# A change to a kernel

A Trainium2 kernel in Tile. Each change is traced through the code before it is run; then its result is given, and at the end why.

## The inputs

From the reference program:

~~~python
D_MODEL = 2048
BATCH = 1
SEQ = 256
DEPTH = 1
CHUNK = 64
N_HEADS_M = 4
HEAD_DIM_M = 256
D_M = N_HEADS_M * HEAD_DIM_M
N_HEADS_SB = 8
HEAD_DIM_SB = 128
D_SB = N_HEADS_SB * HEAD_DIM_SB
CONV_W = 4
D_FF = 5632
D_PLE = 256
Q_BLOCK = 128
ALPHA = (2.0 * DEPTH) ** 0.25
BETA = (8.0 * DEPTH) ** -0.25
LN_EPS = 1e-5
NEG_BIG = -1e30
F_BIAS_LO = 3.0
F_BIAS_HI = 6.0
IN_COLS = 4 * D_M + 2 * N_HEADS_M + 3 * D_SB + 2 * D_MODEL
kernel_name = "hybrid_mlstm_stickbreaking_macaron_deepnorm"
_drawn_inputs = setup_inputs
def setup_inputs(seed: int = 0) -> dict:
    key = jax.random.key(seed)
    ks = jax.random.split(key, 24)
    f32 = jnp.float32
    def nrm(k, shape, scale):
        return jax.random.normal(k, shape, f32) * scale
    col_scale = jnp.concatenate([
        jnp.ones((2 * D_M,), f32), jnp.full((D_M,), BETA, f32),
        jnp.ones((D_M + 2 * N_HEADS_M + 2 * D_SB,), f32), jnp.full((D_SB,), BETA, f32),
        jnp.ones((2 * D_MODEL,), f32)])
    f_bias = jnp.linspace(F_BIAS_LO, F_BIAS_HI, N_HEADS_M, dtype=f32)
    b_gates_m = jnp.concatenate([nrm(ks[5], (DEPTH, N_HEADS_M), 0.1),
                                 f_bias[None, :] + nrm(ks[6], (DEPTH, N_HEADS_M), 0.1)], axis=-1)
    return {
        "x": nrm(ks[0], (BATCH, SEQ, D_MODEL), 1.0),
        "p": nrm(ks[1], (DEPTH, BATCH, SEQ, D_PLE), 1.0),
        "ffn1_w1": nrm(ks[2], (DEPTH, D_MODEL, D_FF), D_MODEL ** -0.5),
        "ffn1_w3": nrm(ks[3], (DEPTH, D_MODEL, D_FF), D_MODEL ** -0.5),
        "ffn1_w2": nrm(ks[4], (DEPTH, D_FF, D_MODEL), BETA * D_FF ** -0.5),
        "ln1_g": 1.0 + nrm(ks[7], (DEPTH, D_MODEL), 0.02),
        "ln1_b": nrm(ks[8], (DEPTH, D_MODEL), 0.02),
        "w_in": nrm(ks[9], (DEPTH, D_MODEL, IN_COLS), D_MODEL ** -0.5) * col_scale,
        "b_gates_m": b_gates_m,
        "conv_m": nrm(ks[10], (DEPTH, CONV_W, 2 * D_M), CONV_W ** -0.5),
        "norm_m": 1.0 + nrm(ks[11], (DEPTH, D_M), 0.02),
        "w_up_m": nrm(ks[12], (DEPTH, D_M, D_MODEL), BETA * D_M ** -0.5),
        "w_up_sb": nrm(ks[13], (DEPTH, D_SB, D_MODEL), BETA * D_SB ** -0.5),
        "w_out": nrm(ks[14], (DEPTH, D_MODEL, D_MODEL), BETA * D_MODEL ** -0.5),
        "ln2_g": 1.0 + nrm(ks[15], (DEPTH, D_MODEL), 0.02),
        "ln2_b": nrm(ks[16], (DEPTH, D_MODEL), 0.02),
        "ffn2_w1": nrm(ks[17], (DEPTH, D_MODEL, D_FF), D_MODEL ** -0.5),
        "ffn2_w3": nrm(ks[18], (DEPTH, D_MODEL, D_FF), D_MODEL ** -0.5),
        "ffn2_w2": nrm(ks[19], (DEPTH, D_FF, D_MODEL), BETA * D_FF ** -0.5),
        "ln3_g": 1.0 + nrm(ks[20], (DEPTH, D_MODEL), 0.02),
        "ln3_b": nrm(ks[21], (DEPTH, D_MODEL), 0.02),
        "w_ple_gate": nrm(ks[22], (DEPTH, D_MODEL, D_MODEL), D_MODEL ** -0.5),
        "w_ple_proj": nrm(ks[23], (DEPTH, D_PLE, D_MODEL), D_PLE ** -0.5),
    }
def setup_inputs(seed=0):
    import zlib
    import numpy as np
    out = dict(_drawn_inputs(seed))
    spreads = {}
    factors = {'ln1_g': 3.088,
     'ln1_b': 2.885,
     'norm_m': 8.0,
     'ln2_g': 3.022,
     'ln2_b': 3.196,
     'ln3_g': 3.201,
     'ln3_b': 3.073}
    for name, (base, spread) in spreads.items():
        noise = np.random.default_rng([zlib.crc32(name.encode()), seed]).standard_normal(out[name].shape)
        drawn = base * np.exp(spread * noise) if base else spread * noise
        out[name] = jnp.asarray(drawn.astype(out[name].dtype))
    for name, factor in factors.items():
        out[name] = (out[name] * factor).astype(out[name].dtype)
    return out
~~~

## The kernel

This version passes the check below. Parts that the changes do not touch are left out, as marked.

~~~python
import heapq
from contextlib import ExitStack
import concourse.bass as bass
import concourse.tile as tile
from concourse import mybir
from concourse._compat import with_exitstack
F32 = mybir.dt.float32
F32R = mybir.dt.float32r
ACT = mybir.ActivationFunctionType
ALU = mybir.AluOpType
P = 128
S = 256
TT = S // P
D = 2048
FF = 5632
HM, DM = 4, 256
HS, DS = 8, 128
PLE = 256
ALPHA = 2.0 ** 0.25
EPS = 1e-5
COL = 512
RAW_BUFS = 8
SPLIT_BUFS = 6
TEMP_BUFS = 8
BIG_BUFS = 22
PSUM_BUFS = 8
SKEW = 6
WARM = 5
WARM2 = 2
EXTRA = (-6, -3, -2)
ON_POOL = (-6, -2, 3, 8)
DELAY = {
    "form": 2.0, "ln_turn": 5.0, "ln_step": 1.7, "h": 3.0, "mt": 3.2,
    "sbt": 4.6, "g0": 3.0, "g1": 4.0, "g2": 12.0, "cv0": 1.0, "cv1": 3.5, "cv2": 1.3,
    "m0": 3.0, "m1": 0.6, "m2": 0.6, "m3": 4.6, "m4": 4.6, "s0": 6.6, "s1": 6.7, "s2": 5.0,
}
class Sched:
    def __init__(self):
        self.now = 0.0
        self.heap = []
        self.count = 0
    def spawn(self, gen, delay=0.0):
        self.count += 1
        heapq.heappush(self.heap, (self.now + delay, self.count, gen))
    def step(self):
        due, _, gen = heapq.heappop(self.heap)
        try:
            delay = next(gen)
        except StopIteration:
            return
        self.count += 1
        heapq.heappush(self.heap, (max(due, self.now) + delay, self.count, gen))
    def run(self):
        while self.heap and self.heap[0][0] <= self.now + 1e-9:
            self.step()
    def until(self, ready):
        while not ready():
            assert self.heap, "nothing left to run"
            self.step()
class ActT:
    def __init__(self, alloc, forms=None):
        self.alloc = alloc
        self.forms = forms
        self.tiles = {}
        self.left = {}
    def get(self, c, tt):
        if (c, tt) not in self.tiles:
            self.tiles[c, tt] = self.alloc()
            self.left[c, tt] = 4
        return self.tiles[c, tt]
    def mark(self, c, tt, n):
        self.left[c, tt] -= n
    def ready(self, c, tt):
        return self.left.get((c, tt)) == 0
class Raw:
    def __init__(self, src, cols):
        self.src, self.cols, self.tile = src, cols, None
class Weight:
    def __init__(self, raw, loads, frees, make=None):
        self.raw, self.loads, self.frees, self.make = raw, loads, frees, make
        self.cols, self.uses, self.index, self.made = raw.cols, 0, None, False
class Unit:
    def __init__(self, tile, tt, acc, act, chunk, sub, start, stop, done):
        self.tile, self.cols, self.tt, self.acc = tile, tile.cols, tt, acc
        self.act, self.chunk, self.sub = act, chunk, sub
        self.start, self.stop, self.done = start, stop, done
        tile.uses += 1
class Boundary:
    pass
def weave(main, side):
    n = sum(isinstance(u, Unit) for u in main)
    out, at, seen = [], 0, 0
    for u in main:
        out.append(u)
        if isinstance(u, Unit):
            seen += 1
            while at < len(side) and at * n < seen * len(side):
                out.append(side[at])
                at += 1
    return out
def flat(pairs):
    return [u for p in pairs for u in p]
def skewed(pairs):
    return [p[0] for p in pairs] + [p[1] for p in pairs]
@with_exitstack
def kernel_body(
    ctx: ExitStack,
    tc: tile.TileContext,
    x, p, ffn1_w1, ffn1_w3, ffn1_w2, ln1_g, ln1_b, w_in, b_gates_m, conv_m, norm_m,
    w_up_m, w_up_sb, w_out, ln2_g, ln2_b, ffn2_w1, ffn2_w3, ffn2_w2, ln3_g, ln3_b,
    w_ple_gate, w_ple_proj, out,
):
    nc = tc.nc
    x, out = x[0], out[0]
    p = p[0, 0]
    w_in, w_out, w_up_m, w_up_sb = w_in[0], w_out[0], w_up_m[0], w_up_sb[0]
    consts = ctx.enter_context(tc.tile_pool(name="consts", bufs=1))
    res_pool = ctx.enter_context(tc.tile_pool(name="res", bufs=1))
    raw_pool = ctx.enter_context(tc.tile_pool(name="raw", bufs=RAW_BUFS))
    split_pool = ctx.enter_context(tc.tile_pool(name="split", bufs=SPLIT_BUFS))
    big_pool = ctx.enter_context(tc.tile_pool(name="big", bufs=BIG_BUFS))
    temp_pool = ctx.enter_context(tc.tile_pool(name="temp", bufs=TEMP_BUFS))
    small = ctx.enter_context(tc.tile_pool(name="small", bufs=4))
    ps_pool = ctx.enter_context(tc.tile_pool(name="ps", bufs=PSUM_BUFS, space=bass.MemoryType.PSUM))
    ctx.enter_context(tc.manual_schedule())
    sched = Sched()
    temps = [0]
    def temp():
        sched.until(lambda: temps[0] < TEMP_BUFS)
        temps[0] += 1
        return temp_pool.tile([P, COL], F32, name="temp", tag="temp")
    def drop(n=1):
        temps[0] -= n
    def misc(shape):
        return ps_pool.tile(shape, F32, name="ms", tag="ps")
    def big(shape=(P, 1024)):
        return big_pool.tile(list(shape), F32, name="big", tag="big")
    def act_tile():
        return big_pool.tile([P, 2, 4, P], F32R, name="actT", tag="big")
    tables = {ACT.Silu: "silu_and_others", ACT.Sigmoid: "sigmoid_and_others", ACT.Sqrt: "sqrt_and_others",
              ACT.Exp: "natural_log_exp_and_others", ACT.Ln: "natural_log_exp_and_others"}
    table = [None]
    def use_table(func):
        if func in tables and tables[func] != table[0]:
            table[0] = tables[func]
            nc.scalar.preload_act_table_set(table[0])
    def activate(out, in_, func, **kw):
        use_table(func)
        nc.scalar.activation(out, in_, func, **kw)
    ones = consts.tile([P, P], F32, name="ones")
    nc.vector.memset(ones[:], 1.0)
    ident = consts.tile([P, P], F32, name="ident")
    nc.gpsimd.affine_select(ident[:], ones[:], pattern=[[-1, P]], compare_op=ALU.is_equal,
                            fill=0.0, base=0, channel_multiplier=1)
    eps = consts.tile([P, 1], F32, name="eps")
    nc.vector.memset(eps[:], EPS)
    xres = [res_pool.tile([P, D], F32, name=f"xres{t}") for t in range(TT)]
    def load_x(c, t):
        cs = slice(c * COL, (c + 1) * COL)
        nc.sync.dma_start(out=xres[t][:, cs], in_=x[t * P:(t + 1) * P, cs])
    tri = consts.tile([P, P], F32, name="tri")
    nc.gpsimd.affine_select(tri[:], ones[:], pattern=[[-1, P]], compare_op=ALU.is_ge,
                            fill=0.0, base=0, channel_multiplier=1)
    sel = consts.tile([HM, HM, P], F32, name="sel")
    nc.vector.memset(sel[:], 1.0)
    nc.gpsimd.affine_select(sel[:], sel[:], pattern=[[-1, HM], [0, P]], compare_op=ALU.is_equal,
                            fill=0.0, base=0, channel_multiplier=1)
    def split_psum(hi, lo, ps):
        nc.scalar.copy(hi, ps)
        nc.vector.tensor_tensor(out=lo, in0=ps, in1=hi, op=ALU.subtract)
    def transposed(src, act, c, t):
        ps = misc([P, 4, P])
        for k in range(4):
            nc.tensor.transpose(ps[:, k], src[:, k * P:(k + 1) * P], ident[:])
        dst = act.get(c, t)
        split_psum(dst[:, 0], dst[:, 1], ps[:])
        act.mark(c, t, 4)
        if act.forms and all(act.ready(c, h) for h in range(TT)):
            sched.spawn(form_turn(act, c), DELAY["form"])
    def form_turn(act, c):
        a = [temp() for _ in range(TT)]
        for t in range(TT):
            src = act.tiles[c, t]
            nc.vector.tensor_tensor(out=a[t].rearrange("q (k s) -> q k s", s=P), in0=src[:, 0], in1=src[:, 1],
                                    op=ALU.add)
        s12, s34 = temp(), temp()
        l, r = slice(0, 2 * P), slice(2 * P, 4 * P)
        for dst, in0, in1, op in ((s12[:, l], a[1][:, l], a[1][:, r], ALU.add),
                                  (s12[:, r], s12[:, l], a[0][:, l], ALU.subtract),
                                  (s34[:, l], a[0][:, l], a[1][:, l], ALU.subtract),
                                  (s34[:, r], a[0][:, r], s12[:, r], ALU.subtract)):
            nc.vector.tensor_tensor(out=dst, in0=in0, in1=in1, op=op)
        drop(2)
        yield 0.0
        for h, src in enumerate((s12, s34)):
            dst = act.forms.get(c, h)
            split_psum(dst[:, 0], dst[:, 1], src.rearrange("q (k s) -> q k s", s=P))
            drop()
            act.forms.mark(c, h, 4)
    def rows_of(w, r, col0, cols):
        return Raw(w[r:r + 2 * P, col0:col0 + cols].rearrange("(k p) c -> p k c", p=P), cols)
    def plain(raw):
        return Weight(raw, [raw], [raw])
    def group(w, row0, rows, col0, cols, act, done, act0=0):
        n = rows // (2 * P)
        accs = [{} for _ in range(TT)]
        pairs = []
        for i in range(n):
            tile = plain(rows_of(w, row0 + 2 * P * i, col0, cols))
            pairs.append([Unit(tile, t, accs[t], act, act0 + i // 2, 2 * (i % 2),
                               i == 0, i == n - 1, done) for t in range(TT)])
        return pairs
    def seven(wa, wb, rows, col0, cols, act, done):
        n = rows // (4 * P)
        accs = {m: {} for m in range(1, 8)}
        def unit(m, i, tile, src, half, sub):
            return Unit(tile, half, accs[m], src, i, sub, i == 0, i == n - 1, lambda ps, t, m=m: done(m, ps))
        def minus(out, a, b):
            def make():
                nc.vector.tensor_tensor(out=out.tile[:, :, :cols], in0=a.tile[:, :, :cols], in1=b.tile[:, :, :cols],
                                        op=ALU.subtract)
            return make
        units = []
        for m, sub in ((1, 0), (2, 2)):
            for i in range(n):
                units.append(unit(m, i, plain(rows_of(wa, (4 * i + sub) * P, col0, cols)), act, 0, sub))
        for i in range(n):
            b11, b12, b22, b21 = (rows_of(w, (4 * i + sub) * P, col0, cols)
                                  for w, sub in ((wa, 0), (wb, 0), (wb, 2), (wa, 2)))
            units += [
                unit(5, i, Weight(b11, [b11, b12], [], minus(b11, b12, b11)), act.forms, 0, 0),
                unit(7, i, Weight(b12, [b22], [b12], minus(b12, b22, b12)), act.forms, 1, 0),
                unit(6, i, Weight(b11, [], [], minus(b11, b22, b11)), act.forms, 0, 2),
                unit(4, i, Weight(b21, [b21], [b11, b21], minus(b21, b11, b21)), act, 1, 2),
                unit(3, i, Weight(b22, [], [b22]), act.forms, 1, 2),
            ]
        return units
    program = []
    def boundary():
        program.append(Boundary())
    class Norm:
        def __init__(self, g, b, act, after):
            self.g_in, self.b_in, self.act, self.after = g, b, act, after
            self.stats, self.half = {}, {}
        def load(self):
            use_table(ACT.Sqrt)
            self.g, self.b = [big(), big()], [big(), big()]
            for k in range(2):
                ks = slice(k * 1024, (k + 1) * 1024)
                nc.sync.dma_start(out=self.g[k][:], in_=self.g_in[ks].partition_broadcast(P))
                nc.sync.dma_start(out=self.b[k][:], in_=self.b_in[ks].partition_broadcast(P))
        def chunk(self, t, c):
            if t not in self.stats:
                self.stats[t] = small.tile([P, 4, 6], F32, name="stats", tag="stats")
            nc.vector.bn_stats(out=self.stats[t][:, c], in_=xres[t][:, c * COL:(c + 1) * COL])
            if c == 3:
                sched.spawn(self.finish(t))
        def finish(self, t):
            mv = small.tile([P, 2], F32, name="mv", tag="mv")
            nc.vector.bn_aggr(out=mv[:], in_=self.stats[t][:])
            rstd = small.tile([P, 1], F32, name="rstd", tag="rstd")
            activate(rstd[:], mv[:, 1:2], ACT.Sqrt, bias=eps[:, 0:1])
            nc.vector.reciprocal(out=rstd[:], in_=rstd[:])
            for c in range(4):
# ... lines 265 to 268 left out
                nc.vector.tensor_tensor(out=xs, in0=xs, in1=self.g[c // 2][:, gs], op=ALU.mult)
                nc.gpsimd.tensor_tensor(out=xs, in0=xs, in1=self.b[c // 2][:, gs], op=ALU.add)
                sched.spawn(self.turn(t, c), DELAY["ln_turn"])
                yield DELAY["ln_step"]
        def turn(self, t, c):
            xs = xres[t][:, c * COL:(c + 1) * COL]
            transposed(xs, self.act, c, t)
            if self.after:
                self.after(xs)
            return
            yield
    def scaled(xs):
        nc.gpsimd.tensor_scalar(out=xs, in0=xs, scalar1=ALPHA, scalar2=None, op0=ALU.mult)
    def ffn(w1, w3, w2, act, norm, skew=True):
        n = FF // COL
        hT = ActT(act_tile)
        def turn(src, c, t):
            transposed(src, hT, c, t)
            drop()
            return
            yield
        def up(c):
            s = {}
            def gate(ps, t):
                s[t] = temp()
                activate(s[t][:], ps, ACT.Silu)
            def hidden(ps, t):
                nc.vector.tensor_tensor(out=s[t][:], in0=ps, in1=s[t][:], op=ALU.mult)
                sched.spawn(turn(s[t], c, t), DELAY["h"] + 2.0 * t)
            return group(w1, 0, D, c * COL, COL, act, gate), group(w3, 0, D, c * COL, COL, act, hidden)
        def up7(c):
            r, held = {}, {}
            def both(out, a, b, op):
                nc.vector.tensor_tensor(out=out, in0=a, in1=b, op=op)
            def done(m, ps):
                held[m] = ps
                if m == 1:
                    r["u"] = temp()
                    nc.scalar.copy(r["u"][:], ps)
                elif m == 2:
                    r["g0"] = temp()
                    both(r["g0"][:], ps, r["u"][:], ALU.add)
                    activate(r["g0"][:], r["g0"][:], ACT.Silu)
                elif m == 6:
                    u, v, z = r["u"], temp(), temp()
                    both(u[:], ps, u[:], ALU.add)
                    both(v[:], held[5], u[:], ALU.add)
                    both(u[:], held[7], u[:], ALU.add)
                    both(z[:], held[5], u[:], ALU.add)
                    r["v"], r["z"] = v, z
                elif m == 4:
                    u, z = r["u"], r["z"]
                    both(u[:], u[:], ps, ALU.subtract)
                    activate(u[:], u[:], ACT.Silu)
                elif m == 3:
                    u, v, z = r["u"], r["v"], r["z"]
                    both(v[:], ps, v[:], ALU.add)
                    both(v[:], v[:], r["g0"][:], ALU.mult)
                    both(z[:], z[:], u[:], ALU.mult)
                    drop(2)
                    sched.spawn(turn(v, c, 0), DELAY["h"])
                    sched.spawn(turn(z, c, 1), DELAY["h"] + 2.0)
            return seven(w1, w3, D, c * COL, COL, act, done)
        def down(c, m):
            pairs = []
            for g in range(D // COL):
                def add(ps, t, g=g):
                    xs = xres[t][:, g * COL:(g + 1) * COL]
                    nc.vector.scalar_tensor_tensor(out=xs, in0=ps, scalar=0.5, in1=xs,
                                                   op0=ALU.mult, op1=ALU.add)
                    if c + m == n:
                        norm.chunk(t, g)
                pairs += group(w2, c * COL, m * COL, g * COL, COL, hT, add, c)
            return pairs
        gate, hidden = up(0)
        program.extend((skewed(gate[:SKEW]) if skew else flat(gate[:SKEW])) + flat(gate[SKEW:]))
        gate2, hidden2 = up(2)
        program.extend(weave(flat(hidden + gate2 + down(0, 1) + hidden2), up7(1)))
        for c in range(4, n - 1, 2):
            gate, hidden = up(c)
            program.extend(weave(flat(gate + down(c - 3, 2) + hidden), up7(c - 1)))
        gate, hidden = up(n - 1)
        mid = down(n - 4, 2)
        program.extend(weave(flat(gate + hidden + mid[:12]), up7(n - 2)))
        program.append(norm.load)
        program.extend(flat(mid[12:] + down(n - 2, 1)))
        tail = down(n - 1, 1)
        program.extend(flat(tail[:-SKEW]) + skewed(tail[-SKEW:]))
        boundary()
    xT = ActT(act_tile, ActT(act_tile))
    def start(c, t):
        xs = xres[t][:, c * COL:(c + 1) * COL]
        transposed(xs, xT, c, t)
        scaled(xs)
        return
        yield
    x1T = ActT(act_tile)
    norm1 = Norm(ln1_g[0], ln1_b[0], x1T, None)
    ffn(ffn1_w1[0], ffn1_w3[0], ffn1_w2[0], xT, norm1, skew=False)
    st = {}
    flags = set()
    def mixer_setup():
        raw = temp()
        nc.sync.dma_start(out=raw[0:64, 0:P], in_=conv_m[0].rearrange("j (b q) -> (j b) q", q=P))
        st["cw"] = small.tile([P, 64], F32, name="cw", bufs=1)
        st["bi"] = small.tile([HM, 1], F32, name="bi", bufs=1)
        st["bf"] = small.tile([HM, 1], F32, name="bf", bufs=1)
        bg = b_gates_m[0].rearrange("(a h) -> a h", h=HM)
        nc.sync.dma_start(out=st["bi"][:], in_=bg[0].rearrange("(h o) -> h o", o=1))
        nc.sync.dma_start(out=st["bf"][:], in_=bg[1].rearrange("(h o) -> h o", o=1))
        def later():
            yield 4.0
            ps = misc([P, 64])
            nc.tensor.transpose(ps[:], raw[0:64, 0:P], ident[0:64, 0:64])
            nc.vector.tensor_copy(out=st["cw"][:], in_=ps[:])
            drop()
            flags.add("cw")
        sched.spawn(later())
    def wait(*names):
        while not all(f in flags for f in names):
            yield 0.6
    sq0 = 2 * DM * HM + 2 * DM * HM + 2 * HM
    def sb_columns(ps, t, first, count):
        for which in range(3):
# ... lines 393 to 397 left out
            if which == 2:
                if (name, t) not in st:
                    st[name, t] = big()
                cs = slice((lo - 16) * DS, (hi - 16) * DS)
                nc.scalar.copy(st[name, t][:, cs], src)
                flags.update((name, t, h - 16) for h in range(lo, hi))
            else:
                stage = temp()
                nc.scalar.copy(stage[:, :(hi - lo) * DS], src)
                sched.spawn(sb_turn(name, t, stage, lo - 8 * which, hi - lo), DELAY["sbt"])
    def sb_turn(name, t, stage, h0, n):
        ps = misc([P, 4, P])
# ... lines 410 to 420 left out
        flags.update((name, t, h) for h in range(h0, h0 + n))
# ... lines 422 to 424 left out
    def gates_done(ps, t):
        stage_g[t] = small.tile([P, 2 * HM], F32, name="gst", tag="gst", bufs=2)
        nc.scalar.copy(stage_g[t][:], ps[:, 0:2 * HM])
        sb_columns(ps[:, 2 * HM:], t, 0, 2)
        if t == TT - 1:
            sched.spawn(gates(), DELAY["g0"])
    def gates():
        ps = misc([HM, 2, S])
# ... lines 433 to 442 left out
        activate(sp, sp, ACT.Ln, bias=ones[0:HM, 0:1])
        yield DELAY["g1"]
        nc.vector.scalar_tensor_tensor(out=zf, in0=zf, scalar=0.0, in1=sp, op0=ALU.min, op1=ALU.subtract)
        nc.vector.tensor_tensor_scan(out=sp, data0=ones[0:HM, 0:1].broadcast_to([HM, S]), data1=zf,
                                     initial=0.0, op0=ALU.mult, op1=ALU.add)
        nc.vector.tensor_tensor(out=ig, in0=ig, in1=sp, op=ALU.subtract)
# ... lines 449 to 451 left out
        st["M"] = zf
        yield DELAY["g2"]
        ps = misc([P, 2, TT, HM])
        for k, src in enumerate((ig, sp)):
            for t in range(TT):
                nc.tensor.transpose(ps[:, k, t], src[:, t * P:(t + 1) * P], ident[0:HM, 0:HM])
        st["a"] = small.tile([P, TT, HM], F32, name="aT", bufs=1)
        st["em"] = small.tile([P, TT, HM], F32, name="em", bufs=1)
# ... lines 460 to 462 left out
    def qk_done(which, g):
        stage = {}
        def done(ps, t):
            stage[t] = temp()
            nc.scalar.copy(stage[t][:], ps)
            if t == TT - 1:
                sched.spawn(conv(which, g, stage), DELAY["cv0"])
        return done
    def conv(which, g, stage):
        yield from wait("cw")
        for e in range(2):
            h = 2 * g + e
            ps = misc([P, 2, S])
            for k in range(2):
                for t in range(TT):
                    nc.tensor.transpose(ps[:, k, t * P:(t + 1) * P],
                                        stage[t][:, (2 * e + k) * P:(2 * e + k + 1) * P], ident[:])
            if ("qk", h) not in st:
                st["qk", h] = big_pool.tile([P, 2, 2, S], F32, name="qk", tag="big")
            acc = temp().rearrange("q (k s) -> q k s", s=S)
            for k in range(2):
                b = 8 * which + 2 * h + k
                w = lambda j: st["cw"][:, j * 16 + b:j * 16 + b + 1]
                activate(acc[:, k], ps[:, k], ACT.Copy, scale=w(3))
                for j in range(3):
                    d = 3 - j
                    nc.vector.scalar_tensor_tensor(out=acc[:, k, d:], in0=ps[:, k, :S - d], scalar=w(j),
                                                   in1=acc[:, k, d:], op0=ALU.mult, op1=ALU.add)
            yield DELAY["cv1"]
            activate(st["qk", h][:, which], acc[:], ACT.Silu)
            drop()
            flags.add(("qk", which, h))
            yield DELAY["cv2"]
        drop(2)
    def v_done(g):
        def done(ps, t):
            if ("v", t) not in st:
                st["v", t] = big((P, HM, DM + 1))
                nc.vector.memset(st["v", t][:, :, DM:], 1.0)
            nc.scalar.copy(st["v", t][:, 2 * g:2 * g + 2, 0:DM], ps.rearrange("q (h d) -> q h d", d=DM))
            flags.add(("v", t, g))
        return done
    def load_norm_m():
        st["nm"] = big()
        nc.sync.dma_start(out=st["nm"][:], in_=norm_m[0].partition_broadcast(P))
    def mo_done(g):
        def done(ps, t):
            if ("mo", t) not in st:
                st["mo", t] = big()
            cs = slice(g * COL, (g + 1) * COL)
            activate(st["mo", t][:, cs], ps, ACT.Sigmoid)
            nc.gpsimd.tensor_tensor(out=st["mo", t][:, cs], in0=st["mo", t][:, cs],
                                    in1=st["nm"][:, cs], op=ALU.mult)
            flags.add(("mo", t, g))
        return done
    ymT, ysbT = ActT(act_tile), ActT(act_tile)
    def diag(tl):
        return tl[:, 0:512].rearrange("q (a s) -> q a s", s=S)[:, :, 0:P]
    def mlstm(h):
        yield from wait("gates", ("qk", 0, h), ("qk", 1, h), ("v", 0, h // 2), ("v", 1, h // 2))
        d = temp()
        ps = misc([P, S])
        nc.tensor.matmul(ps[:], sel[:, h], st["M"], start=True, stop=True)
        for s in range(2):
            activate(d[:, 256 * s:256 + P * s], ps[:, P * s:], ACT.Exp, scale=-1.0,
                                 bias=st["a"][:, s, h:h + 1])
        nc.gpsimd.affine_select(diag(d), diag(d), pattern=[[0, 2], [1, P]], compare_op=ALU.is_ge,
                                fill=0.0, base=0, channel_multiplier=-1)
        yield DELAY["m0"]
        q, k = st["qk", h][:, 0], st["qk", h][:, 1]
        ps = misc([P, 3 * P])
        for s in range(2):
            for b in range(2):
                nc.tensor.matmul(ps[:, 256 * s:256 + P * s], k[:, b, s * P:(s + 1) * P], q[:, b, s * P:],
                                 start=(b == 0), stop=(b == 1))
        nc.vector.scalar_tensor_tensor(out=d[:, 0:3 * P], in0=ps[:], scalar=DM ** -0.5, in1=d[:, 0:3 * P],
                                       op0=ALU.mult, op1=ALU.mult)
        yield DELAY["m1"]
        mv = small.tile([P, TT, 2], F32, name="hmv", tag="hmv")
        r = small.tile([P, TT], F32, name="hr", tag="hr")
        hs = temp().rearrange("q (t e) -> q t e", t=TT)
        for t in range(TT):
            ps = misc([P, DM + 1])
            for s in range(t + 1):
                off = s * 256 + (t - s) * P
                nc.tensor.matmul(ps[:], d[:, off:off + P], st["v", s][:, h], start=(s == 0), stop=(s == t))
            nc.vector.tensor_scalar(out=r[:, t:t + 1], in0=ps[:, DM:], scalar1=-1.0, scalar2=st["em"][:, t, h:h + 1],
                                    op0=ALU.mult, op1=ALU.max)
            nc.vector.tensor_tensor(out=r[:, t:t + 1], in0=ps[:, DM:], in1=r[:, t:t + 1], op=ALU.max)
            nc.vector.reciprocal(out=r[:, t:t + 1], in_=r[:, t:t + 1])
            activate(hs[:, t], ps[:, 0:DM], ACT.Copy, scale=r[:, t:t + 1])
            yield DELAY["m2"]
        drop()
        for t in range(TT):
            stats = small.tile([P, 6], F32, name="hst", tag="hst")
            nc.vector.bn_stats(out=stats[:], in_=hs[:, t])
            nc.vector.bn_aggr(out=mv[:, t], in_=stats[:])
        rstd = small.tile([P, TT, 1], F32, name="hrs", tag="hrs")
        activate(rstd[:], mv[:, :, 1:2], ACT.Sqrt, bias=eps[:, 0:1])
        yield DELAY["m3"]
        yield from wait(("mo", 0, h // 2), ("mo", 1, h // 2))
        nc.vector.reciprocal(out=rstd[:], in_=rstd[:])
        for t in range(TT):
            nc.vector.tensor_scalar(out=hs[:, t], in0=hs[:, t], scalar1=mv[:, t, 0:1], scalar2=rstd[:, t],
                                    op0=ALU.subtract, op1=ALU.mult)
            nc.vector.tensor_tensor(out=hs[:, t], in0=hs[:, t], in1=st["mo", t][:, h * DM:(h + 1) * DM], op=ALU.mult)
        yield DELAY["m4"]
        for t in range(TT):
            ps = misc([P, 2, P])
            for b in range(2):
                nc.tensor.transpose(ps[:, b], hs[:, t, b * P:(b + 1) * P], ident[:])
            dst = ymT.get(h // 2, t)
            bs = slice(2 * (h % 2), 2 * (h % 2) + 2)
# ... lines 576 to 578 left out
    def stick(h):
        yield from wait(*[(n, t, h) for n in ("sq", "sk", "sv") for t in range(TT)])
        q, k = st["sq", "T", h // 4][:, h % 4], st["sk", "T", h // 4][:, h % 4]
        ps = misc([P, 3 * P])
        for s in range(2):
            nc.tensor.matmul(ps[:, 256 * s:256 + P * s], k[:, s * P:(s + 1) * P], q[:, s * P:], start=True, stop=True)
        z, sp = temp(), temp()
        n = slice(0, 3 * P)
# ... lines 587 to 592 left out
        nc.gpsimd.affine_select(diag(sp), diag(sp), pattern=[[0, 2], [1, P]], compare_op=ALU.is_gt,
                                fill=0.0, base=0, channel_multiplier=-1)
        yield DELAY["s1"]
        ps = misc([P, 3 * P])
# ... lines 597 to 600 left out
        nc.gpsimd.affine_select(diag(z), diag(z), pattern=[[0, 2], [1, P]], compare_op=ALU.is_gt,
                                fill=0.0, base=0, channel_multiplier=-1)
        drop()
        yield DELAY["s2"]
        ps = misc([P, S])
# ... lines 606 to 613 left out
    def in_sequence(gens):
        for g in gens:
            yield from g
# ... lines 617 to 639 left out
    def gate_done(g, half):
        def done(ps, t):
            if (g, t) not in gt:
                gt[g, t] = big()
            activate(gt[g, t][:, half * COL:(half + 1) * COL], ps, ACT.Sigmoid)
        return done
    def up_done(g, half):
        def done(ps, t):
            a = gt[g, t][:, half * COL:(half + 1) * COL]
            nc.vector.tensor_tensor(out=a, in0=ps, in1=a, op=ALU.mult)
            if half:
                m = gt[g, t][:, 0:COL]
                nc.vector.tensor_tensor(out=m, in0=m, in1=a, op=ALU.add)
                if g == 3:
                    sched.spawn(merge_turn(g, t), DELAY["mt"])
        return done
    def merge_turn(g, t):
        transposed(gt[g, t], mergedT, g, t)
        return
        yield
    def branch(g, half):
        return flat(group(w_in, 0, D, ga0 + half * D + g * COL, COL, x1T, gate_done(g, half)))
    def ups(g):
        return (flat(group(w_up_m, 0, HM * DM, g * COL, COL, ymT, up_done(g, 0)))
                + flat(group(w_up_sb, 0, HS * DS, g * COL, COL, ysbT, up_done(g, 1))))
    program.extend(branch(0, 0) + branch(0, 1) + branch(1, 0) + branch(1, 1))
    program.extend(ups(0) + ups(1))
    program.extend(branch(2, 0) + branch(2, 1) + ups(2))
    program.extend(branch(3, 0) + branch(3, 1))
    program.append(lambda: [sched.spawn(merge_turn(g, t), 1.0 + 2.0 * g + t) for g in range(3) for t in range(TT)])
    program.extend(ups(3))
    x2T = ActT(act_tile, ActT(act_tile))
    norm2 = Norm(ln2_g[0], ln2_b[0], x2T, scaled)
    def out_done(g):
        def done(ps, t):
            xs = xres[t][:, g * COL:(g + 1) * COL]
            nc.vector.scalar_tensor_tensor(out=xs, in0=xs, scalar=ALPHA, in1=ps, op0=ALU.mult, op1=ALU.add)
            norm2.chunk(t, g)
        return done
    for g in range(4):
        pairs = group(w_out, 0, D, g * COL, COL, mergedT, out_done(g))
        if g == 3:
            program.extend(flat(pairs[:-SKEW]) + skewed(pairs[-SKEW:]))
        else:
            program.extend(flat(pairs))
        if g == 1:
            program.append(norm2.load)
    boundary()
    x3T = ActT(act_tile)
    norm3 = Norm(ln3_g[0], ln3_b[0], x3T, None)
    ffn(ffn2_w1[0], ffn2_w3[0], ffn2_w2[0], x2T, norm3)
    pT = ActT(act_tile)
    proj = {}
    def load_p():
        for t in range(TT):
            raw = temp()
            nc.sync.dma_start(out=raw[:, 0:PLE], in_=p[t * P:(t + 1) * P])
            sched.spawn(turn_p(raw, t), 8.0)
    def turn_p(raw, t):
        ps = misc([P, 2, P])
        for k in range(2):
            nc.tensor.transpose(ps[:, k], raw[:, k * P:(k + 1) * P], ident[:])
        dst = pT.get(0, t)
        split_psum(dst[:, 0, 0:2], dst[:, 1, 0:2], ps[:])
        pT.mark(0, t, 4)
        drop()
        return
        yield
    def proj_done(g):
        def done(ps, t):
            if (g // 2, t) not in proj:
                proj[g // 2, t] = big()
            nc.scalar.copy(proj[g // 2, t][:, (g % 2) * COL:(g % 2 + 1) * COL], ps)
        return done
    def ple_done(c0, n):
        def done(ps, t):
            cs = slice(c0, c0 + n)
            y = temp()[:, :n]
            activate(y, ps, ACT.Sigmoid)
            nc.vector.tensor_tensor(out=y, in0=y, in1=proj[c0 // 1024, t][:, c0 % 1024:c0 % 1024 + n], op=ALU.mult)
            nc.vector.tensor_tensor(out=y, in0=y, in1=xres[t][:, cs], op=ALU.add)
            nc.sync.dma_start(out=out[t * P:(t + 1) * P, cs], in_=y)
            drop()
        return done
    at = len(program) - 40
    program.insert(at, load_p)
    for g in range(4):
        program.extend(flat(group(w_ple_proj[0], 0, PLE, g * COL, COL, pT, proj_done(g))))
    for c0, n in ((0, COL), (512, COL), (1024, COL), (1536, 256), (1792, 256)):
        program.extend(flat(group(w_ple_gate[0], 0, D, c0, n, x3T, ple_done(c0, n))))
    def warm(n):
        ps = misc([P, P])
        for _ in range(n):
            nc.tensor.matmul(ps[:], ones[:], ones[:], start=True, stop=True)
    warm(WARM)
    weights, on_pool, extra = [], set(), set()
    for u in program:
        if isinstance(u, Boundary):
            extra.update(len(weights) + k for k in EXTRA)
            on_pool.update(len(weights) + k for k in ON_POOL)
        elif isinstance(u, Unit) and u.tile.index is None:
            u.tile.index = len(weights)
            weights.append(u.tile)
    raws = [r for w in weights for r in w.loads]
    splits = {}
    pos = {"load": 0, "split": 0, "at": 0, "raw": 0}
    def pieces(j):
        return [slice(0, 1), slice(1, 2)] if j == 0 else [slice(0, 2)]
    def loads(most=len(raws)):
        while pos["load"] < most and pos["raw"] < RAW_BUFS:
            j = pos["load"]
            r = raws[j]
            r.tile = raw_pool.tile([P, 2, COL], F32, name="raw", tag="raw")
            for ks in pieces(j):
                nc.sync.dma_start(out=r.tile[:, ks, :r.cols], in_=r.src[:, ks])
                if j == 0 and ks.start == 0:
                    load_x(0, 1)
            pos["load"] += 1
            pos["raw"] += 1
    def make(j):
        if j == len(weights):
            return
        w = weights[j]
        if w.make and not w.made and all(r.tile is not None for r in w.loads):
            w.make()
            w.made = True
    def split_one():
        j = pos["split"]
        w = weights[j]
        make(j)
        assert w.made or not w.make
        r = w.raw.tile[:, :, :w.cols]
        if j in extra:
            splits[j] = [big_pool.tile([P, 2, COL], F32R, name="big", tag="big") for _ in range(2)]
        else:
            both = split_pool.tile([P, 2, 2, COL], F32R, name="split", tag="split")
            splits[j] = [both[:, 0], both[:, 1]]
        hi, lo = (h[:, :, :w.cols] for h in splits[j])
        engine = nc.gpsimd if j in on_pool else nc.vector
        for ks in pieces(j):
            nc.scalar.copy(hi[:, ks], r[:, ks])
            make(j + 1)
            engine.tensor_tensor(out=lo[:, ks], in0=r[:, ks], in1=hi[:, ks], op=ALU.subtract)
        pos["split"] += 1
        pos["raw"] -= len(w.frees)
        for r in w.frees:
            r.tile = None
        loads()
    def splits_due():
        live = sum(j not in extra for j in splits)
        most = pos["at"] + 3 if pos["at"] < 8 else len(weights)
        while pos["split"] < most and (live < SPLIT_BUFS or pos["split"] in extra):
            live += pos["split"] not in extra
            split_one()
    for c in range(4):
        if c == 0:
            load_x(0, 0)
            loads(1)
        for t in range(TT):
            if c:
                load_x(c, t)
            sched.spawn(start(c, t), max(0.01 * t, 5.2 * c + 1.3 * t - 2.6))
        loads(2 * c + 2)
    sched.run()
    split_one()
    sched.now = 0.02
    sched.run()
    splits_due()
    warm(WARM2)
    for u in program:
        if isinstance(u, Boundary):
            continue
        if not isinstance(u, Unit):
            u()
            continue
        sched.until(lambda: u.act.ready(u.chunk, u.tt))
        j = u.tile.index
        pos["at"] = max(pos["at"], j)
        while pos["split"] <= j:
            split_one()
        if u.start:
            u.acc["ps"] = ps_pool.tile([P, COL], F32, name="mm", tag="ps")
        ps = u.acc["ps"][:, :u.cols]
        a, w = u.act.tiles[u.chunk, u.tt], splits[j]
        for k in range(2):
            hi, lo = a[:, 0, u.sub + k], a[:, 1, u.sub + k]
            first, last = u.start and k == 0, u.stop and k == 1
            nc.tensor.matmul(ps, hi, w[0][:, k, :u.cols], start=first, stop=False)
            nc.tensor.matmul(ps, hi, w[1][:, k, :u.cols], start=False, stop=False)
            nc.tensor.matmul(ps, lo, w[0][:, k, :u.cols], start=False, stop=last)
        sched.now += 6 * 0.2161 * u.cols / COL
        u.tile.uses -= 1
# ... lines 832 to 838 left out
_INS = ["x", "p", "ffn1_w1", "ffn1_w3", "ffn1_w2", "ln1_g", "ln1_b", "w_in", "b_gates_m", "conv_m", "norm_m",
        "w_up_m", "w_up_sb", "w_out", "ln2_g", "ln2_b", "ffn2_w1", "ffn2_w3", "ffn2_w2", "ln3_g", "ln3_b",
        "w_ple_gate", "w_ple_proj"]
_OUTS = [((1, S, D), "float32")]
def kernel(**inputs):
# ... lines 844 to 848 left out
    for name in _INS:
        a = np.ascontiguousarray(inputs[name])
        arrays[f"in_{name}_dram"] = a
        args.append(nc.dram_tensor(f"in_{name}_dram", a.shape, mybir.dt.from_np(a.dtype), kind="ExternalInput").ap())
    for i, (shape, dtype) in enumerate(_OUTS):
        dt = mybir.dt.from_np(np.dtype(dtype))
        args.append(nc.dram_tensor(f"out_{i}_dram", shape, dt, kind="ExternalOutput").ap())
# ... lines 856 to 860 left out
~~~

## The check

Each version is built for the chip and then run in the instruction-level simulator with its race detector on. The run must end, and the outputs must be finite and agree with the reference within bounds. A version can fail by a data race, a semaphore race, a deadlock, NaN or inf, wrong values, a read of memory that it has not written, or a refusal by the build. The simulator fills memory that was never written with NaN and refuses most reads of bytes that still belong to an earlier tile. Tile gives a tile its slot at its first write; tiles of one tag take their slots in the order in which the code first writes them, while other ready work may be reordered; a deadlock over slots is found when the kernel is built. The race detector takes semaphore waits and drains, with what follows from them, as order. Queue order serves between TensorE's matmuls and transposes, except in the row-tile case below; on another engine it does not order a compute instruction's write after an earlier compute instruction's read, whatever the distance. It also counts as data races, when nothing orders them, two engines on one PSUM bank and 32-partition quadrant, reads included; two matmuls from different row tiles of one tiling mode into one bank and quadrant; and two Pool instructions in which different Q7 cores both read or both write the same 16 partitions, the cores being counted from each operand's start partition. A wait on an engine's compute instruction covers its earlier compute instructions. Most reads of SBUF or PSUM bytes last written under another tensor's name are refused, padding included.

## Change 1, to the kernel above

~~~diff
--- before.py
+++ after.py
@@ -21,8 +21,8 @@
 COL = 512
 RAW_BUFS = 8
 SPLIT_BUFS = 6
-TEMP_BUFS = 8
-BIG_BUFS = 22
+TEMP_BUFS = 7
+BIG_BUFS = 21
 PSUM_BUFS = 8
 SKEW = 6
 WARM = 5
@@ -30,7 +30,7 @@
 EXTRA = (-6, -3, -2)
 ON_POOL = (-6, -2, 3, 8)
 DELAY = {
-    "form": 2.0, "ln_turn": 5.0, "ln_step": 1.7, "h": 3.0, "mt": 3.2,
+    "form": 18.0, "ln_turn": 5.0, "ln_step": 1.7, "h": 3.0, "mt": 3.2,
     "sbt": 4.6, "g0": 3.0, "g1": 4.0, "g2": 12.0, "cv0": 1.0, "cv1": 3.5, "cv2": 1.3,
     "m0": 3.0, "m1": 0.6, "m2": 0.6, "m3": 4.6, "m4": 4.6, "s0": 6.6, "s1": 6.7, "s2": 5.0,
 }
@@ -120,6 +120,7 @@
     split_pool = ctx.enter_context(tc.tile_pool(name="split", bufs=SPLIT_BUFS))
     big_pool = ctx.enter_context(tc.tile_pool(name="big", bufs=BIG_BUFS))
     temp_pool = ctx.enter_context(tc.tile_pool(name="temp", bufs=TEMP_BUFS))
+    v_pool = ctx.enter_context(tc.tile_pool(name="v", bufs=TT))
     small = ctx.enter_context(tc.tile_pool(name="small", bufs=4))
     ps_pool = ctx.enter_context(tc.tile_pool(name="ps", bufs=PSUM_BUFS, space=bass.MemoryType.PSUM))
     ctx.enter_context(tc.manual_schedule())
@@ -161,10 +162,6 @@
     tri = consts.tile([P, P], F32, name="tri")
     nc.gpsimd.affine_select(tri[:], ones[:], pattern=[[-1, P]], compare_op=ALU.is_ge,
                             fill=0.0, base=0, channel_multiplier=1)
-    sel = consts.tile([HM, HM, P], F32, name="sel")
-    nc.vector.memset(sel[:], 1.0)
-    nc.gpsimd.affine_select(sel[:], sel[:], pattern=[[-1, HM], [0, P]], compare_op=ALU.is_equal,
-                            fill=0.0, base=0, channel_multiplier=1)
     def split_psum(hi, lo, ps):
         nc.scalar.copy(hi, ps)
         nc.vector.tensor_tensor(out=lo, in0=ps, in1=hi, op=ALU.subtract)
@@ -176,7 +173,7 @@
         split_psum(dst[:, 0], dst[:, 1], ps[:])
         act.mark(c, t, 4)
         if act.forms and all(act.ready(c, h) for h in range(TT)):
-            sched.spawn(form_turn(act, c), DELAY["form"])
+            sched.spawn(form_turn(act, c), DELAY["form"] + 5.0 * c)
     def form_turn(act, c):
         a = [temp() for _ in range(TT)]
         for t in range(TT):
@@ -368,6 +365,11 @@
     st = {}
     flags = set()
     def mixer_setup():
+        sel = big()[0:HM, 0:HM * P].rearrange("q (h s) -> q h s", s=P)
+        nc.vector.memset(sel, 1.0)
+        nc.gpsimd.affine_select(sel, sel, pattern=[[-1, HM], [0, P]], compare_op=ALU.is_equal,
+                                fill=0.0, base=0, channel_multiplier=1)
+        st["sel"] = sel
         raw = temp()
         nc.sync.dma_start(out=raw[0:64, 0:P], in_=conv_m[0].rearrange("j (b q) -> (j b) q", q=P))
         st["cw"] = small.tile([P, 64], F32, name="cw", bufs=1)
@@ -497,7 +499,7 @@
     def v_done(g):
         def done(ps, t):
             if ("v", t) not in st:
-                st["v", t] = big((P, HM, DM + 1))
+                st["v", t] = v_pool.tile([P, HM, DM + 1], F32, name="v", tag="v")
                 nc.vector.memset(st["v", t][:, :, DM:], 1.0)
             nc.scalar.copy(st["v", t][:, 2 * g:2 * g + 2, 0:DM], ps.rearrange("q (h d) -> q h d", d=DM))
             flags.add(("v", t, g))
@@ -522,7 +524,7 @@
         yield from wait("gates", ("qk", 0, h), ("qk", 1, h), ("v", 0, h // 2), ("v", 1, h // 2))
         d = temp()
         ps = misc([P, S])
-        nc.tensor.matmul(ps[:], sel[:, h], st["M"], start=True, stop=True)
+        nc.tensor.matmul(ps[:], st["sel"][:, h], st["M"], start=True, stop=True)
         for s in range(2):
             activate(d[:, 256 * s:256 + P * s], ps[:, P * s:], ACT.Exp, scale=-1.0,
                                  bias=st["a"][:, s, h:h + 1])
@@ -721,7 +723,7 @@
             nc.sync.dma_start(out=out[t * P:(t + 1) * P, cs], in_=y)
             drop()
         return done
-    at = len(program) - 40
+    at = len(program) - 24
     program.insert(at, load_p)
     for g in range(4):
         program.extend(flat(group(w_ple_proj[0], 0, PLE, g * COL, COL, pT, proj_done(g))))
~~~

### Trace

1. The diff, hunk by hunk.
- `TEMP_BUFS` 8 to 7, tag "temp", 2,048 bytes per slot. `BIG_BUFS` 22 to 21, tag "big".
- `DELAY["form"]` 2.0 to 18.0, with a later `+ 5.0 * c`: the times of `form_turn` for `xT` and `x2T`.
- New `v_pool`, bufs `TT` = 2, tag "v".
- `sel` leaves `consts`. It becomes a view of a `big()` tile made in `mixer_setup`, kept in `st["sel"]`.
- `st["v", t]` moves from "big" to "v".
- The `mlstm` matmul reads `st["sel"][:, h]`.
- `load_p` is inserted 24 entries from the end instead of 40.

2. Space. The widest "big" tile was v: 4 * 257 * 4 = 4,112 bytes, 4,128 when rounded to 32. The others are 4,096 (`[P, 2, 4, P]`, `[P, 1024]`, `[P, 2, 2, S]`, `[P, 2, COL]`). Before: 22 * 4,128 + 8 * 2,048 + 2,048 for sel = 109,248. After: 21 * 4,096 + 2 * 4,128 + 7 * 2,048 = 108,608. The sum falls by 640 bytes, so space refuses nothing.

3. The new sel. VectorE memsets partitions 0 to 3, columns 0 to 511, of the big tile; Pool then selects in place. The view `[4, 4, 128]` indexed by h gives `[4, 128]`, the stationary operand with K = 4 and M = 128, against `st["M"]` of `[4, 256]`. Both operands start at partition 0 in SBUF, and only written bytes are read. Tile orders the writes and the read of the one tile. The write stands in `mixer_setup`, ahead of the mixer's head turns; its place in the program is among the lines left out, but `flags` "cw" and then `("qk", ...)`, which `mlstm` waits for, come from the same function. The operand is legal and written.

4. The v tiles. Only t = 0 and 1 are made, one per slot. The ones column is the memset of `[:, :, DM:]`, and the rest comes from `v_done` with g = 0 and 1. `mlstm` waits for `("v", t, h // 2)`. Nothing reuses a slot.

5. Do later forms starve seven temps? A unit costs 1.2966 us. In the first ffn, gate 0 ends near 20.8. Forms come due near 18, 27, 38 and 48. `up7(1)` is 28 units woven into 64; its m = 1 result comes near 35 (one temp), and m = 2 near 53. Hidden 0 holds `s[0]`, `s[1]` until about 50. At 38 and 48 the held temps are s, s and u, which is 3, and `form_turn` takes 4: 7 in all. It fits exactly. The first m = 5 unit, needing `forms` chunk 0, stands after 16 + 19 + 8 units, about 55 us, so every form has run by then. If one were late, `sched.until` would step it.

6. `load_p`. Its two raw temps are turned 8 us later, about 6 units, with about 23 units left before the boundary. `turn_p` writes `dst[:, 0, 0:2]` and `dst[:, 1, 0:2]`; the projection reads sub 0 and 1 only. This closes.

7. Big slots in the ffn. `xT` has 8 tiles, its forms 8, and hT two chunks at once, 4: 20 tiles. `down(c - 3, 2)` stands before `hidden`, so the old hT chunks end before the next are written. 20 fits in 21. At the end of the ffn the 16 have largely gone when `norm.load` takes 4.

8. Big slots after the mixer. Is 21 enough for the gate tiles? The order is `branch(0, 0) + branch(0, 1) + branch(1, 0) + branch(1, 1)`, `ups(0) + ups(1)`, `branch(2, 0) + branch(2, 1) + ups(2)`, then branch 3, then the lambda that spawns the merges of g = 0, 1, 2, then `ups(3)`. Tiles live when `branch(2, 0)` finishes:
- `x1T`: 4 chunks * 2 = 8, all read again by `branch(2, 1)` and branch 3.
- `ymT`: 1,024 rows, 2 chunks * 2 = 4, all written for `ups(0)`, read again by `ups(2)` and `ups(3)`.
- `ysbT`: likewise 4.
- `gt[0, *]` and `gt[1, *]`: 4, read by `merge_turn`, which is spawned only after branch 3.
- `gt[2, 0]` and `gt[2, 1]`: 2, made by `gate_done(2, 0)`.
The sum is 22, the old `BIG_BUFS` exactly. sel, v, mo, nm and qk are counted as gone, so moving v out gives nothing back here.

9. The same count must agree with the passing code at branch 3: `gt[3, 0]` and `gt[3, 1]` make 24 against 22. Those two wait for the next releases. `branch(3, 1)` reads `x1T` chunk 0 with its first two weights, and up to `SPLIT_BUFS` = 6 weights are split ahead of use. TensorE, accumulating in other PSUM banks, can finish with chunk 0 of both halves while ScalarE stands at `gt[3, 0]`. So that claim is met by instructions which need nothing behind it. The old version has no cycle at 24.

10. Can `gt[2, 1]` be rescued the same way with 21 slots? It takes the 22nd slot at its first write, the Sigmoid after `branch(2, 0)` for t = 1. The next release of any of the other 21 is `x1T` chunk 0 in `branch(3, 1)`. In between stand `branch(2, 1)` (8 weights), `ups(2)` (4 + 4) and `branch(3, 0)` (8), 24 weights, each with `nc.scalar.copy(hi...)`. Only about 6 are split ahead. `tc.manual_schedule()` makes ScalarE issue its instructions in the order written, so the further copies stand behind the blocked Sigmoid. TensorE runs out of split weights, `x1T` is never released, and the Sigmoid never gets its slot. `branch(2, 1)`'s own results also go into `gt[2, *]`. This is a cycle.

11. Could an unseen line change this? The definition of `gt` is among the lines left out, but `gate_done` fills it through `big()` when a key is missing, and the old constant equals the sum of step 8.

12. Weighing. Values, operands and the space total hold. Temps fit at 7. The big pool is one slot short at `gt[2, 1]`, whatever the timing, because every live tile has a reader that needs something behind the blocked write. The forecast is a deadlock over slots, found when the kernel is built.

Verdict before the run: it deadlocks (chance of passing: 10 in 100).

### Result

The version deadlocked.

~~~text
DeadlockException: Deadlock detected!
Tile big_9371 (needed by I-9372, InstActivation from kernel.py::150) is waiting for a slot of tag 'big' (without tag= or offset=, a tile's tag is its name) of pool 'big' (bufs=21); all of that tag's slots are held by actT_5489, actT_5515, actT_5562, actT_5585, actT_5593, actT_5619, actT_5645, actT_5675, actT_7023, actT_7029, actT_7236, actT_7242, actT_8090, actT_8093, actT_8523, actT_8526, big_8426, big_8435, big_8788, big_8797, big_9363.
Tile raw_9376 (needed by I-9377, InstDMACopy from kernel.py::756) is waiting for a slot of tag 'raw' (without tag= or offset=, a tile's tag is its name) of pool 'raw' (bufs=8); all of that tag's slots are held by raw_9234, raw_9253, raw_9270, raw_9287, raw_9304, raw_9321, raw_9338, raw_9355.
If the tiles on a line above must be live at the same time, raise bufs= for their tag or give some of them another tag.
  line 858, in kernel: with tile.TileContext(nc) as tc:
~~~

## Trying a fix

Steps 8 to 10 found this fault. `big_9371` is `gt[2, 1]`; the 21 holders are sixteen `actT` tiles and five `big` tiles, the last `gt[2, 0]`. `raw_9376` only follows. A repair must seat one more tile within space; the "v" slots stand idle by then, so both `gt[2, *]` fit there.

~~~diff
--- before.py
+++ after.py
@@ -643,5 +643,5 @@
         def done(ps, t):
             if (g, t) not in gt:
-                gt[g, t] = big()
+                gt[g, t] = v_pool.tile([P, 1024], F32, name="gt", tag="v") if g == 2 else big()
             activate(gt[g, t][:, half * COL:(half + 1) * COL], ps, ACT.Sigmoid)
         return done
~~~

`branch(2, 0)` now leaves 20 tiles in "big". `gt[3, 0]` takes the 21st slot, and only `gt[3, 1]` waits for `x1T` chunk 0, the rescue of step 9. The v tiles' last readers, in `mlstm`, precede `ups(0)`, so their slots come free. A gate tile's 4,096 bytes fit under 4,112; the total stays 108,608. The risk is a later "big" peak in the second ffn that this deadlock hid, but step 7's count leaves room. Chance of passing: 87 in 100.

The patched version passed the check.

The run confirms that both `gt[2, *]` tiles fit in the idle "v" slots and that 21 slots then suffice, the second ffn included; it was not made on a chip. The patch cures the fault and gives up nothing of the change. "precede `ups(0)`" is unproven, since the placing of `mlstm` is left out: `ready` forces those readers only ahead of `ups(0)`'s units on `ymT` chunk 1, still before `branch(2, 0)`.

## Why change 1 failed

A tile keeps its slot until its last use is done, and Tile gives a slot at the first write. Where `tc.manual_schedule()` fixes each engine's order, as here, a blocked first write is therefore safe only if some release needs neither its result nor anything behind it on the same engine. The message gives the first half: all slots of the tag are held. Before the change, 22 slots met the 22 tiles that must be live together.

On a chip. The build stops while the instructions are being ordered, so no program exists and nothing reaches a chip.

The trace in hindsight. The forecast was right, and by the real cause; steps 8 and 10 decide it and hold.

Step 7 is false in "`down(c - 3, 2)` stands before `hidden`" for the last section, which is `flat(gate + hidden + mid[:12])`: hT chunks 7, 8 and 10 are live together, 6 tiles, and 8 + 8 + 6 = 22 nominally. It fits because chunk 0 of `xT` and its forms have had their last readers by then. The try's "step 7's count leaves room" leans on the same false count.

Step 3 is false in "come from the same function": `mixer_setup` leads to the flag "cw" only, and `conv`, which waits for "cw", sets the `("qk", ...)` flags. Its conclusion stands.

Step 5 is false in "until about 50": `turn` drops those temps 3 and 5 us after the multiply, about 52 and 56. The sum of 7 stands.

The failing build got past the first ffn and into the mixer as far as `branch(2, 0)`, but not to the second ffn. The patched version settles 7 temps and 21 slots for the second ffn and the moved `load_p` too. Step 11 rests on the left-out definition of `gt`.

To carry over. When a change lowers a pool's bufs because one kind of tile moved out, recount the live tiles at the pool's fullest point: if the moved tiles were already dead there, their departure frees nothing. Then check whether the next release needs anything that waits for the blocked first write, for example behind it on its engine, where `tc.manual_schedule()` fixes the order, behind it in the tag's order of first writes, or through its result.
